# A change to a kernel

A Trainium2 kernel in raw Bass. Each change is traced through the code before it is run; then its result is given, and at the end why.

## The inputs

From the reference program:

~~~python
D_MODEL = 1024
BATCH = 1
SEQ = 256
DEPTH = 2
N_HEADS = 16
N_KV_GROUPS = 2
HEADS_PER_GROUP = N_HEADS // N_KV_GROUPS
HEAD_DIM = 64
N_KV_PARTS = 6
N_BRANCH = 3
L_CMP = 32
STRIDE_CMP = 16
L_SLC = 64
N_SEL = 16
WINDOW = 512
Q_CHUNK = 64
CONV_WIDTH = 31
FFN_HIDDEN = -(-(8 * D_MODEL) // (3 * 256)) * 256
EPS = 1e-6
NEG = -1e30
FORCE = 1e9
DEPTH_2 = 1
N_MEM = 256
D_MIX = D_MODEL
ML_HEADS = 4
ML_DH = D_MIX // 2 // ML_HEADS
ML_W = ML_HEADS * ML_DH
ML_CHUNK = 64
CONV_W = 4
FX_HEADS = 8
FX_DH = (D_MIX - ML_W) // FX_HEADS
FX_W = FX_HEADS * FX_DH
Q_BLOCK = 128
X_HEADS = 4
X_DH = D_MODEL // X_HEADS
D_FF = 4 * D_MODEL
IN_SIZES = (2 * ML_W, ML_W, ML_W, ML_HEADS, ML_HEADS, FX_W, FX_W, FX_W, FX_HEADS)
IN_COLS = 4 * ML_W + 2 * ML_HEADS + 3 * FX_W + FX_HEADS
_drawn_inputs = setup_inputs
def setup_inputs(seed=0):
    out = dict(first_inputs(seed))
    for name, value in second_inputs(seed + 1).items():
        if name != "x":
            out[name + "_2"] = value
    return out
def setup_inputs(seed=0):
    import zlib
    import numpy as np
    out = dict(_drawn_inputs(seed))
    spreads = {}
    factors = {'a_ln_b': 3.12,
     'cmp_pos_k': 8.0,
     'b_norm': 4.921,
     'ml_conv_b_2': 8.0,
     'ml_b_i_2': 64.0,
     'ml_b_f_2': 34.936,
     'fx_b_f_2': 26.168,
     'ln_x_2': 5.077,
     'ln_mem_2': 3.583}
    for name, (base, spread) in spreads.items():
        noise = np.random.default_rng([zlib.crc32(name.encode()), seed]).standard_normal(out[name].shape)
        drawn = base * np.exp(spread * noise) if base else spread * noise
        out[name] = __import__('jax').numpy.asarray(drawn.astype(out[name].dtype))
    for name, factor in factors.items():
        out[name] = (out[name] * factor).astype(out[name].dtype)
    return out
~~~

## The kernel

This version passes the check below. Parts that the changes do not touch are left out, as marked.

~~~python
from contextlib import ExitStack
import concourse.bass as bass
from concourse import mybir
F32 = mybir.dt.float32
F32R = mybir.dt.float32r
ACT = mybir.ActivationFunctionType
ALU = mybir.AluOpType
AX = mybir.AxisListType
P = 128
S, D = 256, 1024
TT = S // P
KT = D // P
EPS = 1e-6
# ... lines 14 to 18 left out
HEADS, GROUPS, DH = 16, 2, 64
NCMP = 15
MLH, MLD = 4, 128
FXH = 8
# ... lines 23 to 33 left out
CONV, FFN0, NSA, FFN1, MEM, MID, IN2, CROSS, FF, LAST = range(10)
def build_kernel(nc, a, out):
    col, n = {}, 0
    for name, rows in VECS:
        col[name] = n
# ... lines 39 to 41 left out
    with ctx:
        def sb(name, shape, dt=F32):
            return ctx.enter_context(nc.sbuf_tensor(name, shape, dt))
        def halves(name, shape):
            return sb(name + "_hi", shape, F32R), sb(name + "_lo", shape, F32R)
        def sem(name):
            return ctx.enter_context(nc.semaphore(name))
# ... lines 49 to 57 left out
        PAD = TAPS - 1
# ... lines 59 to 63 left out
        gain_row = sb("gain_row", [P, D])
        gain_ml = sb("gain_ml", [P, MLH * MLD])
        ident = sb("ident", [P, P])
        ones = sb("ones", [P, P])
        mean_w = sb("mean_w", [P, P])
        vecT = sb("vecT", [P, P])
# ... lines 70 to 75 left out
        nhalf = sb("nhalf", [P, 8])
        eps_col = sb("eps_col", [P, 1])
# ... lines 78 to 83 left out
        msq = sb("msq", [P, 20])
# ... lines 85 to 102 left out
        bank = [ctx.enter_context(nc.psum_tensor(f"bank{i}", [P, 512], F32)) for i in range(8)]
        def weights_of(i):
            return pt[:, i % 4, :] if i % 4 < 2 else scaled[:, i % 4 - 2, :]
        def scores_of(i):
            return gain_row[:, 0:800] if i % 4 == 2 else soft[:, min(i % 4, 2), :]
        def fx_weights(i):
            at = 3 * P * (i // 2 % 2)
            return pt[:, i % 2, at:at + 3 * P]
        rows_r = softf[:, 2048:2048 + S]
        pivot, offset, mean, ln_rstd = [softf[:, S * n:S * n + S] for n in range(4, 8)]
        gates_f = gain_row[0:48, 0:S]
        kvs = vf[:, 1536:2048].rearrange("p (b t) -> p b t", b=2)
        vecs = ptf[:, 0:P]
        taps = vf[0:TAPS + TAPS2, 0:D]
        pos = ptf[0:32, 256:512]
        QUAD, NQ = 32, P // 32
        ROUNDS, SPAN = 8, S + 28
        CONV_DVE = [0, 1]
# ... lines 121 to 129 stand in the diff
        at = RING * NQ * SPAN
        quad_w = actf[:, at:at + RING * NQ * ROUNDS * QUAD].rearrange("p (r a j c) -> p r a j c", a=NQ, j=ROUNDS, c=QUAD)
        quad_taps = ptf[:, 512:512 + NQ * KT * ROUNDS].rearrange("p (a f j) -> p a f j", a=NQ, f=KT)
        quad_one = ptf[:, 768:768 + QUAD]
        window = ptf[:, 0:2 * 16 * 2 * NCMP].rearrange("p (b m g n) -> p b m g n", b=2, m=16, g=GROUPS)
# ... lines 135 to 150 left out
        def gate_of(n, i):
            at = HEADS * (1 + n % 2) + i
# ... lines 153 to 180 left out
        quad_built = sem("quad_built")
        quad_loaded = [sem(f"quad_loaded{i}") for i in range(RING)]
        quad_done = sem("quad_done")
        u_stored = [sem(f"u_stored{i}") for i in range(len(CONV_PE))]
# ... lines 185 to 192 left out
        consts_built = sem("consts_built")
# ... lines 194 to 213 left out
        half_copied = sem("half_copied")
        bank_taken = sem("bank_taken")
        glu_done = sem("glu_done")
        conv_out = sem("conv_out")
# ... lines 218 to 225 stand in the diff
        squares_summed = sem("squares_summed")
        pivot_ready = sem("pivot_ready")
        var_ready = sem("var_ready")
        std_ready = sem("std_ready")
        normed = sem("normed")
        silu_ready = sem("silu_ready")
        pads_zero = sem("pads_zero")
# ... lines 233 to 248 left out
        dve_link = sem("dve_link")
# ... lines 250 to 370 left out
        def splitter(emit):
            at = [0]
# ... lines 373 to 409 left out
        def tok(t):
            return slice(P * t, P * t + P)
        block = ctx.enter_context(nc.Block())
        vec_loads, tap_loads, pos_loads = [], [], []
        for name, rows in VECS:
            s = a[name]
            vec_loads.append((vecs[col[name]:col[name] + rows, :],
# ... lines 417 to 420 left out
        for b, name in enumerate(("cmp_pos_k", "cmp_pos_v")):
# ... lines 422 to 425 left out
        def _(sp):
            for t in range(TT):
                sp.dma_start(h[:, t, :], a["x"][0].rearrange("(t p) n -> p t n", p=P)[:, t, :]
                             ).then_inc(x_loaded[t], 16)
# ... lines 430 to 441 stand in the diff
                                 ).then_inc(quad_loaded[slot], 16)
            conv_at = {8: [2], 9: [3], 10: [4], 11: [5], 12: [6, 7]}
            for c, parts in enumerate(chunks):
                for ft in conv_at.get(c, []):
                    shifted_copies(ft)
                if c == max(conv_at):
                    sp.wait_ge(quad_loaded[(len(CONV_PE) - 1) % RING], 16 * NQ * (len(CONV_PE) // RING))
                if c >= RAWS:
                    last = c - RAWS
                    if is_split[last]:
                        sp.wait_ge(*lo_count(last))
                    else:
                        sp.wait_ge(*freed[last])
                for place, src in parts:
                    sp.dma_start(place(raw[c % RAWS]), src).then_inc(raw_loaded[c % RAWS], 16)
            for t in range(TT):
                sp.wait_ge(out_ready, t + 1)
                sp.dma_start(out[0].rearrange("(t p) n -> p t n", p=P)[:, t, :],
                             scaled[:, t, :]).then_inc(out_stored, 16)
            sp.wait_ge(out_stored, 32)
        @block.gpsimd
        def _(pool):
            nc.gpsimd.memset(ident[:, :], 0.0).then_inc(pool_step, 1)
            nc.gpsimd.memset(nhalf[:, :], -0.5).then_inc(pool_step, 1)
            nc.gpsimd.memset(eps_col[:, :], EPS).then_inc(pool_step, 1)
            pool.wait_ge(pool_step, 3)
            nc.gpsimd.affine_select(out=ident[:, :], in_=ident[:, :], compare_op=ALU.not_equal, fill=1.0,
                                    base=0, pattern=[[-1, P]], channel_multiplier=1).then_inc(consts_built, 1)
            for dst, src in pool_loads:
                pool.dma_start(dst, src).then_inc(vecs_loaded_pool, 16)
            def root(k):
                for t in range(TT):
                    c = TT * k + t
                    pool.wait_ge(ss_ready, c + 1)
                    nc.gpsimd.tensor_scalar(msq[:, c:c + 1], ssq[:, c:c + 1], EPS, None,
                                            ALU.add).then_inc(ms_ready, 1)
                    pool.wait_ge(ms_ready, c + 1)
                    nc.gpsimd.tensor_tensor(rstd[:, c:c + 1], msq[:, c:c + 1], nhalf[:, 0:1],
                                            ALU.pow).then_inc(rstd_ready, 1)
            root(CONV)
            nc.gpsimd.memset(mean_w[:, :], 1.0 / D).then_inc(pool_step, 1)
# ... lines 483 to 493 left out
            def mask(m, pattern, base, step):
                nc.gpsimd.affine_select(out=m, in_=m, compare_op=ALU.is_ge, fill=NEG, base=base,
                                        pattern=pattern, channel_multiplier=step).then_inc(consts_built, 1)
            for m in (dist8, causal):
                mask(m[:, 0:P], [[-1, P]], 0, 1)
                mask(m[:, P:3 * P], [[-1, 2 * P]], P, 1)
            mask(dist8c[:, :, :], [[P, 2], [-16, 16]], -31, 1)
            mask(causalT[:, 0:2 * P], [[1, 2 * P]], 0, -1)
# ... lines 502 to 510 stand in the diff
            nc.gpsimd.memset(u[:, 5:8, PAD:PAD + S], 0.0).then_inc(cmp_zero, 1)
            for i in range(HEADS):
                slope = 2.0 ** (-8.0 * (i + 1) / HEADS)
                nc.gpsimd.tensor_scalar(biases[:, i, 0:3 * P], dist8[:, :], slope, None, ALU.mult)
# ... lines 515 to 529 left out
            nc.gpsimd.tensor_scalar(den[:, 4, :], den[:, 3, :], 1.0 / MLD, EPS, ALU.mult,
                                    ALU.add).then_inc(ml_ms, 1)
            pool.wait_ge(ml_ms, 1)
            nc.gpsimd.tensor_tensor(den[:, 5, :], den[:, 4, :], nhalf[:, :], ALU.pow).then_inc(ml_rstd, 1)
# ... lines 534 to 536 left out
        def _(sc):
# ... lines 538 to 555 left out
            def diagonals_of(k):
# ... lines 557 to 560 left out
                for t in range(TT):
                    if k == IN2:
                        sc.wait_ge(rr_ready, 1)
                        scale = rr[:, t:t + 1]
                    else:
                        sc.wait_ge(rstd_ready, TT * k + t + 1)
                        scale = rstd[:, TT * k + t:TT * k + t + 1]
                    nc.scalar.activation(root_diag[:, t, :], ident[:, :], ACT.Copy,
                                         scale=scale).then_inc(root_diag_ready, 1)
            def take_hi(k, which=0, ns=range(4)):
                name, off = gains[k][which]
                for n in ns:
# ... lines 573 to 576 left out
                    for kt in (2 * n, 2 * n + 1):
                        g = col[name] + off + kt
                        x = nc.scalar.activation(xn[0][:, kt, :], bank[n][:, S * (kt % 2):S * (kt % 2) + S], ACT.Copy,
                                                 scale=vecT[:, g:g + 1])
# ... lines 581 to 590 left out
            sc.wait_ge(consts_built, 1)
# ... lines 592 to 601 left out
            def conv_evac(n):
                ft = CONV_PE[n]
                sc.wait_ge(quad_done, n + 1)
                nc.scalar.activation(v[:, ft, :], bank[4 + n % 4][:, 0:S], ACT.Identity,
                                     bias=vecT[:, col["a_dw_b"] + ft:col["a_dw_b"] + ft + 1]
                                     ).then_inc(conv_out, 1)
            def square_about_pivot(j):
                sc.wait_ge(centred, j + 1)
                part = u[:, SQUARES[j], PAD:PAD + S]
                nc.scalar.activation(part, part, ACT.Square).then_inc(squared, 1)
            def small_loads():
                for b, name in enumerate(("phi_k_w2", "phi_v_w2")):
                    sc.dma_start(phi2[:, b, :], a[name]).then_inc(small_loaded, 16)
                sc.dma_start(gain_row[:, :], a["a_pw2_b"].broadcast_to([P, D])).then_inc(bias_loaded, 16)
                sc.wait_ge(pads_zero, 1)
                for b, (name, m) in enumerate((("fx_b_f_2", FXH), ("ml_b_f_2", MLH), ("ml_b_i_2", MLH))):
                    sc.dma_start(gate_bias[0:m, b:b + 1], a[name].rearrange("a n -> n a")).then_inc(small_loaded, 16)
# ... lines 619 to 625 stand in the diff
                sc.wait_ge(up_done, ft + 1)
                if ft >= 4:
                    sc.wait_ge(glu_done, ft - 3)
                nc.scalar.activation(softf[:, S * (ft % 4):S * (ft % 4) + S], bank[ft % 4][:, S:2 * S], ACT.Sigmoid,
# ... lines 630 to 658 stand in the diff
                                         scale=vecT[:, col["a_ln_g"] + ft:col["a_ln_g"] + ft + 1]
                                         ).then_inc(silu_ready, 1)
                    if first or ft % 2:
                        part = (slice(None), slice(ft if first else ft - 1, ft + 1), tok(t))
                        sc.wait_ge(silu_ready, n + 1)
                        nc.scalar.activation(xn[0][part], v[part], ACT.Copy).then_inc(silu_hi, 1)
            def ffn_act(which, between=None):
                stage = f"ffn{which}"
                def copy_gate(ft):
                    b = slice(S * (ft % 4), S * (ft % 4) + S)
                    sc.wait_ge(first_tile, WIDE0[stage] // 2 + ft + 1)
                    nc.scalar.activation(softf[:, b], bank[2 * (ft % 2)][:, 0:S], ACT.Copy).then_inc(half_copied, 1)
                def copy_up(ft):
                    b = slice(S * (ft % 4), S * (ft % 4) + S)
# ... lines 673 to 676 left out
                def silu(ft):
                    b = slice(S * (ft % 4), S * (ft % 4) + S)
                    sc.wait_ge(gate_scaled, FT * which + ft + 1)
                    nc.scalar.activation(softf[:, b], softf[:, b], ACT.Silu).then_inc(gate_act, 1)
                def hidden_hi(ft):
                    b = slice(S * (ft % 4), S * (ft % 4) + S)
                    sc.wait_ge(glu_done, UP0[stage] + ft + 1)
# ... lines 684 to 708 left out
            def nsa_exp(i):
                s = scores_of(i)
                sc.wait_ge(shifted, i + 1)
                for n, piece in enumerate(NSA_PIECES):
                    x = nc.scalar.activation(s[:, piece], s[:, piece], ACT.Exp, scale=-1.0,
                                             bias=nmax[:, i % 2, n:n + 1], accum_out=rsum[:, i % 2, n:n + 1])
                x.then_inc(exp_done, 1)
            through(chunk_of["gates"][0])
            def cmp_exps(g):
                sc.wait_ge(cmp_shifted, g + 1)
                part = cmp_s[:, :, P * g:P * g + P]
                nc.scalar.activation(part, part, ACT.Exp, scale=DH ** -0.5).then_inc(cmp_exp, 1)
# ... lines 721 to 729 left out
            for g in range(GROUPS):
                for e in range(2):
                    at = (2 + g) * NCMP
# ... lines 733 to 735 left out
            for b in range(4):
                if b == 1:
                    sc.wait_ge(gates_turned, 1)
                    for t in range(TT):
                        x = nc.scalar.activation(gates[:, t, :], bank[4][:, S + 48 * t:S + 48 * t + 48], ACT.Sigmoid,
                                                 scale=rstd[:, TT * NSA + t:TT * NSA + t + 1])
# ... lines 742 to 787 left out
            sc.dma_start(gain_row[:, :], a["final_norm"].rearrange("(a n) -> a n", a=1)
                         .broadcast_to([P, D])).then_inc(gains_loaded, 16)
# ... lines 790 to 799 left out
            sc.dma_start(gain_row[:, :], a["ln_f_2"].rearrange("(a n) -> a n", a=1)
                         .broadcast_to([P, D])).then_inc(last_gain_loaded, 16)
# ... lines 802 to 805 left out
            for ft in range(KT):
                sc.wait_ge(conv4_done, ft + 1)
                nc.scalar.activation(v[:, ft, :], v[:, ft, :], ACT.Silu).then_inc(qk_ready, 1)
            through(chunk_of["ml_o"][1] + 2)
            sc.wait_ge(in2_done, 6)
            for t in range(TT):
                nc.scalar.activation(mlo[:, t, :], bank[6 + t][:, :], ACT.Sigmoid,
                                     scale=rr[:, t:t + 1]).then_inc(mlo_ready, 1)
# ... lines 814 to 833 left out
            def mlstm_exp(i):
# ... lines 835 to 837 left out
                nc.scalar.activation(w[:, S:3 * P], w[:, S:3 * P], ACT.Exp,
                                     bias=rcol[:, 1, i:i + 1]).then_inc(ml_exp, 1)
# ... lines 840 to 845 left out
            def fx_exp(i):
# ... lines 847 to 850 left out
                nc.scalar.activation(s[:, P:3 * P], s[:, P:3 * P], ACT.Exp, scale=-1.0,
                                     bias=nmax[:, i % 2, 1:2],
# ... lines 853 to 865 left out
            for i in range(FXH):
# ... lines 867 to 874 left out
                if i == 1:
                    sc.wait_ge(ml_copied, MLH + 1)
                    nc.scalar.activation(mlsq, num[:, :, 0:MLD], ACT.Square).then_inc(act_link, 1)
# ... lines 878 to 921 left out
            for g in range(D_FF // S):
# ... lines 923 to 931 left out
                sc.wait_ge(glu_done, n + 1)
# ... lines 933 to 940 left out
        def _(ve):
            links = [0]
            def link(x):
                links[0] += 1
                x.then_inc(dve_link, 1)
                ve.wait_ge(dve_link, links[0])
# ... lines 947 to 964 left out
            def add(k, t, c, scale=None):
                ve.wait_ge(acc_done, 4 * residuals.index(k) + ends(k).index((t, c)) + 1)
                part, acc = h[:, t, 512 * c:512 * c + 512], bank[acc_bank(k, t, c)][:, :]
                if scale is None:
                    x = nc.vector.tensor_tensor(part, part, acc, ALU.add)
                else:
                    x = nc.vector.scalar_tensor_tensor(out=part, in0=acc, scalar=scale[:, t:t + 1], in1=part,
                                                       op0=ALU.mult, op1=ALU.add)
                x.then_inc(h_ready, 1)
            def boundary(k, of=None):
                a = added[k]
                last, scale = last_before(a), None
                if of is None:
                    add(a, 0, 0)
                    add(a, 1, 0)
# ... lines 980 to 985 stand in the diff
                    scale = rstd[:, TT * of:TT * of + TT]
                    through(last + 1)
                    add(a, 0, 0, scale)
                    add(a, 1, 0, scale)
                    add(a, 0, 1, scale)
                    take(k, ns=(0, 1))
                    add(a, 1, 1, scale)
                take(k, ns=(2, 3))
                through(last + 3)
            def copy_rows(k):
                ve.wait_ge(r_turned, r_order.index(k) + 1)
# ... lines 997 to 1002 stand in the diff
                nc.vector.memset(quad_u[P - QUAD:P, r, :, SPAN - 1:SPAN], 0.0).then_inc(quad_set, 1)
            ve.wait_ge(pre_turned, 1)
            nc.vector.tensor_copy(vecT[:, :], bank[4][:, 0:P]).then_inc(pre_copied, 1)
            ve.wait_ge(pre_copied, 1)
            through(0)
            take(CONV)
            both = vecT[:, col["ln1_2"]:col["ln1_2"] + KT]
            nc.vector.tensor_tensor(both, both, vecT[:, col["final_norm"]:col["final_norm"] + KT], ALU.mult)
            def glu_pw1(ft):
                through(chunk_of["pw1"][ft] + 2)
                ve.wait_ge(gate_act, ft + 1)
                b = col["a_pw1_b"] + ft
                nc.vector.scalar_tensor_tensor(
                    out=u[:, ft, PAD:PAD + S], in0=bank[ft % 4][:, 0:S], scalar=vecT[:, b:b + 1],
                    in1=softf[:, S * (ft % 4):S * (ft % 4) + S], op0=ALU.add, op1=ALU.mult).then_inc(glu_done, 1)
# ... lines 1018 to 1031 left out
            def quad_weights(n):
                if n >= RING:
                    ve.wait_ge(quad_done, n - RING + 1)
                shape = [P, NQ, ROUNDS, QUAD]
                nc.vector.tensor_tensor(quad_w[:, n % RING, :, :, :],
                                        quad_taps[:, :, CONV_PE[n], :].unsqueeze(3).broadcast_to(shape),
                                        quad_one[:, :].unsqueeze(1).unsqueeze(1).broadcast_to(shape),
                                        ALU.mult).then_inc(quad_built, 1)
            def about_pivot(j):
                part = u[:, SQUARES[j], PAD:PAD + S]
                for n, ft in enumerate(CONV_PE):
                    if ft in range(KT)[SQUARES[j]]:
                        ve.wait_ge(conv_out, n + 1)
# ... lines 1045 to 1062 stand in the diff
                    ve.wait_ge(pivot_ready, 1)
                    about_pivot(0)
                for ft in CONV_DVE:
                    tap, dst, src = tapT[:, ft, j:j + 1], v[:, ft, :], u[:, ft, j:j + S]
                    b = col["a_dw_b"] + ft
                    if j == 0:
                        ve.wait_ge(glu_done, ft + 1)
                        x = nc.vector.tensor_scalar(dst, src, tap, vecT[:, b:b + 1], ALU.mult, ALU.add)
                    else:
                        ve.wait_ge(conv_link, tap_done[ft])
                        x = nc.vector.scalar_tensor_tensor(out=dst, in0=src, scalar=tap, in1=dst,
                                                           op0=ALU.mult, op1=ALU.add)
# ... lines 1075 to 1080 left out
            ve.wait_ge(conv_dve, 2)
            about_pivot(1)
            def add_to(dst, src):
                link(nc.vector.tensor_tensor(dst, dst, src, ALU.add))
            def squares(ft, n=1):
# ... lines 1086 to 1149 stand in the diff
                silu_low(g, 1)
# ... lines 1151 to 1160 stand in the diff
                    nc.vector.tensor_scalar(memraw[:, t, :], memraw[:, t, :], rstd[:, TT * MEM + t:TT * MEM + t + 1],
                                            None, ALU.mult).then_inc(mem_scaled, 1)
            def glu(which, between=None):
                stage = f"ffn{which}"
                def columns(ft):
                    return slice(S * (ft % 4), S * (ft % 4) + S)
                def sum_halves(dst, ft, j):
                    n = WIDE0[stage] + 2 * ft + j + 1
                    ve.wait_ge(half_copied, n)
                    nc.vector.tensor_tensor(dst, bank[2 * (ft % 2) + j][:, S:2 * S], dst, ALU.add).then_inc(bank_taken, 1)
# ... lines 1171 to 1174 left out
                def hidden(ft):
# ... lines 1176 to 1178 left out
                    nc.vector.tensor_tensor(ptf[:, b], ptf[:, b], softf[:, b], ALU.mult).then_inc(glu_done, 1)
# ... lines 1180 to 1197 left out
            ve.wait_ge(bias_added, TT)
# ... lines 1199 to 1207 left out
            for b in range(2):
                for q in range(2):
                    for g in range(GROUPS):
# ... lines 1211 to 1213 left out
                        for part in range(2):
                            ms = slice(8 * part, 8 * part + 8)
                            nc.vector.tensor_tensor(window[DH * q:DH * q + DH, b, ms, g, :], kv[:, :, part:part + NCMP],
                                                    pos_q[:, ms].unsqueeze(2).broadcast_to([DH, 8, NCMP]),
                                                    ALU.add).then_inc(window_ready, 1)
# ... lines 1219 to 1238 left out
            ve.wait_ge(consts_built, 9)
# ... lines 1240 to 1245 left out
            def nsa_shift(i):
# ... lines 1247 to 1250 left out
                for n, piece in enumerate(NSA_PIECES):
                    t, branch = n // 2, n % 2
                    if t == 0:
                        src, bias = bank[i % 2][:, piece], biases[:, i, 0:P]
                    else:
                        src, bias = bank[2 + i % 2][:, S * branch:S * branch + S], biases[:, i, P:3 * P]
                    x = nc.vector.tensor_tensor_reduce(out=scores_of(i)[:, piece], in0=src, in1=bias,
                                                       scale=-DH ** -0.5, scalar=3e38, op0=ALU.add, op1=ALU.min,
                                                       accum_out=nmax[:, i % 2, n:n + 1])
                x.then_inc(shifted, 1)
            def nsa_inverse(i):
# ... lines 1262 to 1264 left out
                nc.vector.reciprocal(rcol[:, i % 2, 0:4], rsum[:, i % 2, 0:4]).then_inc(inverse_ready, 1)
# ... lines 1266 to 1285 left out
            def cmp_shift(g):
# ... lines 1287 to 1295 left out
                nc.vector.tensor_tensor(s, s, top.unsqueeze(3).broadcast_to([P, TT, 8, 16]),
                                        ALU.subtract).then_inc(cmp_shifted, 1)
            def cmp_weigh(g):
# ... lines 1299 to 1301 left out
                share = cmp_stat[:, 2 + g, 0:16].rearrange("p (t h) -> p t h", t=TT)
# ... lines 1303 to 1386 left out
            nc.vector.tensor_scalar(pick, none.broadcast_to([P, FXH]), 0.0, None, ALU.mult).then_inc(term_zero, 1)
            ve.wait_ge(term_zero, 1)
            for n in range(3):
                at = slice(32 * n, 32 * n + FXH)
# ... lines 1391 to 1421 left out
            nc.vector.tensor_scalar(row[:, 4:6, :], row[:, 2:4, :], 1.0, None, ALU.add).then_inc(rows_done, 1)
# ... lines 1423 to 1481 left out
            def fx_shift(i):
# ... lines 1483 to 1487 left out
                nc.vector.tensor_tensor_reduce(out=s[:, 0:P], in0=b[:, 0:P], in1=causal[:, 0:P],
                                               scale=-DH ** -0.5, scalar=3e38, op0=ALU.add, op1=ALU.min,
                                               accum_out=nmax[:, i % 2, 0:1])
                nc.vector.tensor_tensor_reduce(out=s[:, P:3 * P], in0=b[:, P:3 * P], in1=causal[:, P:3 * P],
                                               scale=-DH ** -0.5, scalar=3e38, op0=ALU.add, op1=ALU.min,
# ... lines 1493 to 1532 left out
            for i in range(FXH):
# ... lines 1534 to 1540 left out
                if i == FXH - 1:
                    for t in range(TT):
                        ve.wait_ge(o_hi, HEADS // 2 + FXH // 2 + t)
                        less_hi(xn[1][:, 0:MLH, tok(t)], bank[2 * t][:, :].rearrange("p (h c) -> p h c", h=MLH),
                                xn[0][:, 0:MLH, tok(t)]).then_inc(ml_ready, 1)
# ... lines 1546 to 1590 left out
            for g in range(D_FF // S):
# ... lines 1592 to 1594 left out
                if g == 0:
                    for j in range(2):
                        at = slice(S * j, S * j + S)
# ... lines 1598 to 1603 left out
                x.then_inc(glu_done, 1)
# ... lines 1605 to 1618 left out
        def _(te):
            mm = nc.tensor.matmul
# ... lines 1621 to 1777 left out
            te.wait_ge(consts_built, 1)
            def turn_vecs():
                te.wait_ge(vecs_loaded, 16 * len(act_loads))
                te.wait_ge(vecs_loaded_pool, 16 * len(pool_loads))
                nc.tensor.transpose(bank[4][:, 0:P], vecs, ident[:, :]).then_inc(pre_turned, 1)
# ... lines 1783 to 1802 left out
            def conv(n):
                slot = n % RING
                te.wait_ge(quad_built, n + 1)
                if n == 2:
                    te.wait_ge(pre_copied, 3)
                te.wait_ge(quad_loaded[slot], 16 * NQ * (n // RING + 1))
                if n >= 4:
                    te.wait_ge(conv_out, n - 3)
                for j in range(ROUNDS):
                    for q in range(NQ):
                        x = mm(bank[4 + n % 4][QUAD * q:QUAD * q + QUAD, 0:S], quad_w[:, slot, q, j, :],
                               quad_u[:, slot, q, 4 * j:4 * j + S], start=j == 0, stop=j == ROUNDS - 1)
                x.then_inc(quad_done, 1)
            for ft in range(KT):
                feature_pair("pw1", ft, ft % 4, (glu_done, ft - 3) if ft >= 4 else None,
                             xn_before[CONV] if ft == 0 else None)
                if ft == 0:
                    turn_taps()
                if ft == 1:
# ... lines 1822 to 1829 stand in the diff
            te.wait_ge(glu_done, 5)
            for n, ft in enumerate(PIVOT):
                te.wait_ge(conv_out, n + 1)
# ... lines 1833 to 1866 stand in the diff
                for t in range(TT):
                    for half in range(2):
                        if len(parts) == half:
                            parts.append(weights("pw2", half, 4))
# ... lines 1871 to 1876 stand in the diff
                        if half:
                            x.then_inc(acc_done, 1)
                        elif t:
                            used(c, x)
                for half in range(2):
                    c, w = weights("pw2", 2 + half, 4)
                    for t in range(TT):
                        x = tokens(bank[acc_bank(FFN0, t, 1)][:, :], w, ALL, t, 4 * half, 4 * half + 4)
                        if half:
                            x.then_inc(acc_done, 1)
                    if half == 0:
                        used(c, x)
                        turn_half(FFN0, 0)
# ... lines 1890 to 1931 left out
            def cmp_scores(g):
                te.wait_ge(q_ready, 2 * g + 2)
                for p in range(4 * g, 4 * g + 4):
                    for t in range(TT):
                        at = P * t + 32 * (p % 4)
# ... lines 1937 to 1945 left out
            for b in range(4):
# ... lines 1947 to 1961 left out
                if b == 0:
# ... lines 1963 to 1973 left out
                    for g in range(GROUPS):
                        for e in range(2):
                            at = S + P * g + DH * e
# ... lines 1977 to 1995 left out
            def nsa_pv(p):
# ... lines 1997 to 2013 left out
                mm(bank[6 + p % 2][:, 0:S], cmp_v[j, g, :], cmp_t[j, g, :], start=False, stop=True).then_inc(pv_done, 2)
# ... lines 2015 to 2064 left out
            def mlstm_score(i):
# ... lines 2066 to 2070 left out
                mm(s[:, S:3 * P], v[:, 4 + i, P:S], v[:, i, P:S], start=True, stop=True).then_inc(ml_score, 1)
            def mlstm_pv(i):
# ... lines 2073 to 2081 left out
                mm(dst[:, MLV:2 * MLV], p[:, S:3 * P], mlv[:, 1, i, :], start=False, stop=True).then_inc(ml_num, 1)
# ... lines 2083 to 2108 left out
            def fx_scores(j):
# ... lines 2110 to 2114 left out
                for cols, tokens_in, keys in ((slice(0, P), tok(0), slice(0, P)), (slice(P, 3 * P), tok(1), slice(0, S))):
# ... lines 2116 to 2118 left out
                    for e in range(2):
                        at = 2 * j + e
# ... lines 2121 to 2201 left out
            def x_pv(i):
                te.wait_ge(pt_second, HEADS + FXH + i + 1)
                for half in range(2):
                    at = S * i + P * half
# ... lines 2206 to 2242 left out
~~~

## The check

Each version is built for the chip and then run in the instruction-level simulator with its race detector on. The run must end, and the outputs must be finite and agree with the reference within bounds. A version can fail by a data race, a semaphore race, a deadlock, NaN or inf, wrong values, a read of memory that it has not written, or a refusal by the build. The simulator fills memory that was never written with NaN and refuses most reads of bytes that still belong to an earlier tile.

## Change 1, to the kernel above

~~~diff
--- before.py
+++ after.py
@@ -121,9 +121,13 @@
         CONV_PE = [2, 3, 4, 5, 6, 7]
         RING = 3
         PIVOT = CONV_PE[0:3]
-        SQUARES = [slice(2, 5), slice(0, 2), slice(5, 7), slice(7, 8)]
+        SQUARES = [slice(2, 5), slice(0, 2), slice(5, 6)]
         tile_sum = softf[:, 0:S]
-        LAST_BANK = [5, 6]
+        ln_col = sb("ln_col", [P, 2 * TT])
+        minus_first = sb("minus_first", [P, 1])
+        SUMMED = [0, 4]
+        HALVED = [6, 7]
+        HALF_BANK = [[4, 7], [5, 6]]
         NORMED = [[1, 2, 3, 3, 4, 4, 5, 5], [6, 6, 7, 7, 8, 8, 9, 9]]
         u_rows = nc.dram_tensor("u_rows", (KT, P, PAD + S), F32, kind="Internal").ap()
         quad_u = actf[:, 0:RING * NQ * SPAN].rearrange("p (r a x) -> p r a x", a=NQ, x=SPAN)
@@ -218,8 +222,9 @@
         bias_loaded = sem("bias_loaded")
         bias_added = sem("bias_added")
         tiles_summed = sem("tiles_summed")
-        offset_ready = sem("offset_ready")
         offset_squared = sem("offset_squared")
+        inverse_col = sem("inverse_col")
+        inverse_rows = sem("inverse_rows")
         stat_done = sem("stat_done")
         centred = sem("centred")
         squared = sem("squared")
@@ -430,12 +435,15 @@
             def shifted_copies(ft):
                 n = CONV_PE.index(ft)
                 slot = n % RING
+                if n == 5:
+                    sp.wait_ge(glu_done, ft + 1)
+                    sp.dma_start(u_rows[ft], u[:, ft, :]).then_inc(u_stored[n], 16)
                 sp.wait_ge(u_stored[n], 16)
                 if n == 0:
                     sp.wait_ge(quad_set, RING)
                 if n >= RING:
                     sp.wait_ge(quad_done, n - RING + 1)
-                for g in range(NQ):
+                for g in range(NQ if n < 5 else NQ // 2):
                     w = SPAN - (g == NQ - 1)
                     sp.dma_start(quad_u[QUAD * g:QUAD * g + QUAD, slot, :, 0:w],
                                  u_rows[ft].rearrange("(a c) x -> c a x", c=QUAD)[:, :, g:g + w]
@@ -502,9 +510,13 @@
             mask(causalT[:, 2 * P:3 * P], [[1, P]], 0, -1)
             nc.gpsimd.affine_select(out=valid[:, :], in_=valid[:, :], compare_op=ALU.is_ge, fill=0.0,
                                     base=-31, pattern=[[0, 1]], channel_multiplier=1).then_inc(consts_built, 1)
-            for n, ft in enumerate(CONV_PE):
+            for n, ft in enumerate(CONV_PE[0:5]):
                 pool.wait_ge(glu_done, ft + 1)
                 pool.dma_start(u_rows[ft], u[:, ft, :]).then_inc(u_stored[n], 16)
+            for t in range(TT):
+                pool.wait_ge(var_ready, t + 1)
+                nc.gpsimd.tensor_tensor(ln_col[:, TT + t:TT + t + 1], ln_col[:, t:t + 1], nhalf[:, 0:1],
+                                        ALU.pow).then_inc(inverse_col, 1)
             root(FFN0)
             pool.wait_ge(h_ready, h_count(FFN0, 1))
             pool.wait_ge(consts_built, 9)
@@ -619,7 +631,7 @@
                 sc.dma_start(gain_ml[:, :], a["ml_norm_2"].broadcast_to([P, MLH * MLD])).then_inc(gains_loaded, 16)
             for ft in range(KT):
                 through(chunk_of["pw1"][ft] + 2)
-                if ft >= 5:
+                if 5 <= ft < 7:
                     conv_evac(ft - 5)
                 if ft == KT - 1:
                     small_loads()
@@ -630,29 +642,41 @@
                                      bias=vecT[:, col["a_pw1_b"] + 8 + ft:col["a_pw1_b"] + 9 + ft]
                                      ).then_inc(gate_act, 1)
             through(chunk_of["pw2"][2])
-            nc.scalar.activation(msq[:, 18:19], eps_col[:, :], ACT.Sqrt)
+            conv_evac(2)
+            sc.wait_ge(u_stored[5], 16)
+            sc.wait_ge(quad_done, 5 - RING + 1)
+            for g in range(NQ // 2, NQ):
+                w = SPAN - (g == NQ - 1)
+                sc.dma_start(quad_u[QUAD * g:QUAD * g + QUAD, 5 % RING, :, 0:w],
+                             u_rows[7].rearrange("(a c) x -> c a x", c=QUAD)[:, :, g:g + w]
+                             ).then_inc(quad_loaded[5 % RING], 16)
+            nc.scalar.activation(msq[:, 18:19], eps_col[:, :], ACT.Silu)
+            def half_evac(i, t):
+                ft = HALVED[i]
+                sc.wait_ge(quad_done, 5 + 2 * t + i)
+                nc.scalar.activation(v[:, ft, tok(t)], bank[HALF_BANK[i][t]][:, tok(t)], ACT.Identity,
+                                     bias=vecT[:, col["a_dw_b"] + ft:col["a_dw_b"] + ft + 1]).then_inc(conv_out, 1)
+            def half_square(i, t):
+                sc.wait_ge(centred, 4 + 2 * t + i)
+                part = u[:, HALVED[i], PAD + P * t:PAD + P * t + P]
+                nc.scalar.activation(part, part, ACT.Square).then_inc(squared, 1)
+            square_about_pivot(0)
             conv_evac(3)
-            square_about_pivot(0)
-            conv_evac(4)
             square_about_pivot(1)
+            half_evac(0, 0)
             square_about_pivot(2)
-            for t in range(TT):
-                sc.wait_ge(quad_done, 6 + t)
-                nc.scalar.activation(v[:, 7, tok(t)], bank[LAST_BANK[t]][:, tok(t)], ACT.Identity,
-                                     bias=vecT[:, col["a_dw_b"] + 7:col["a_dw_b"] + 8]).then_inc(conv_out, 1)
-            for t in range(TT):
-                sc.wait_ge(centred, 4 + t)
-                part = u[:, 7, PAD + P * t:PAD + P * t + P]
-                nc.scalar.activation(part, part, ACT.Square).then_inc(squared, 1)
-            sc.wait_ge(offset_ready, 1)
-            nc.scalar.activation(offset, offset, ACT.Square).then_inc(offset_squared, 1)
-            sc.wait_ge(var_ready, 1)
-            nc.scalar.activation(ln_rstd, ln_rstd, ACT.Sqrt, bias=eps_col[:, :]).then_inc(std_ready, 1)
-            nc.scalar.activation(msq[:, 17:18], eps_col[:, :], ACT.Silu)
+            half_square(0, 0)
+            half_evac(1, 0)
+            half_square(1, 0)
+            half_evac(0, 1)
+            half_square(0, 1)
             for t in range(TT):
                 for ft in range(KT):
                     n = KT * t + ft
                     first = t == 0 and ft < 2
+                    if n == 0:
+                        half_evac(1, 1)
+                        half_square(1, 1)
                     sc.wait_ge(normed, NORMED[t][ft])
                     nc.scalar.activation(v[:, ft, tok(t)], v[:, ft, tok(t)], ACT.Silu,
                                          bias=vecT[:, col["a_ln_b"] + ft:col["a_ln_b"] + ft + 1],
@@ -980,6 +1004,9 @@
                     through(last + 1)
                     take(k, ns=(0, 1))
                     through(last + 2)
+                    if k == FFN0:
+                        add_bias(1)
+                        ve.wait_ge(bias_added, 2 * TT)
                     add(a, 0, 1)
                     add(a, 1, 1)
                 else:
@@ -997,6 +1024,8 @@
                 link(nc.vector.tensor_copy(rows_r, bank[7][:, 0:S]))
             def by_rows_r(dst, src, f):
                 return nc.vector.tensor_tensor(dst, src, rows_r.unsqueeze(1).broadcast_to([P, f, S]), ALU.mult)
+            ve.wait_ge(consts_built, 1)
+            nc.vector.tensor_scalar(minus_first[:, :], ident[:, 0:1], -1.0, None, ALU.mult)
             nc.vector.memset(gate_bias[:, :], 0.0).then_inc(pads_zero, 1)
             nc.vector.memset(u[:, :, 0:PAD], 0.0).then_inc(pads_zero, 1)
             for r in range(RING):
@@ -1045,18 +1074,20 @@
                         ve.wait_ge(u_stored[n], 16)
                 nc.vector.tensor_tensor(part, v[:, SQUARES[j], :], pivot.unsqueeze(1).broadcast_to(
                     [P, len(range(KT)[SQUARES[j]]), S]), ALU.subtract).then_inc(centred, 1)
-            glu_at = {1: 2, 4: 3, 8: 4, 13: 5, 19: 6, 26: 7}
+            glu_at = {1: 2, 4: 3, 8: 4, 13: 5, 19: 6, 23: 7}
             ve.wait_ge(glu_done, 2)
             taps_done, tap_done = 0, {}
             for j in range(TAPS):
                 if j in glu_at:
                     glu_pw1(glu_at[j])
-                    quad_weights(glu_at[j] - 2)
+                    if glu_at[j] < 7:
+                        quad_weights(glu_at[j] - 2)
                     if glu_at[j] == 3:
                         ve.wait_ge(pre_turned, 3)
                         nc.vector.tensor_copy(posT[:, :, :].rearrange("p b l -> p (b l)"),
                                               bank[6][:, 0:64]).then_inc(pre_copied, 1)
                 if j == 28:
+                    quad_weights(5)
                     ve.wait_ge(stat_done, 1)
                     nc.vector.tensor_scalar(pivot, bank[0][:, 0:S], KT / len(PIVOT), None,
                                             ALU.mult).then_inc(pivot_ready, 1)
@@ -1086,64 +1117,73 @@
                 return u[:, ft:ft + n, PAD:PAD + S]
             link(nc.vector.tensor_tensor(tile_sum, v[:, 0, :], v[:, 1, :], ALU.add))
             ve.wait_ge(conv_out, 4)
-            add_to(tile_sum, v[:, CONV_PE[3], :])
             about_pivot(2)
-            nc.vector.tensor_tensor(tile_sum, tile_sum, v[:, CONV_PE[4], :], ALU.add).then_inc(tiles_summed, 1)
+            nc.vector.tensor_tensor(tile_sum, tile_sum, v[:, CONV_PE[3], :], ALU.add).then_inc(tiles_summed, 1)
+            def half_about_pivot(i, t):
+                ve.wait_ge(conv_out, 5 + 2 * t + i)
+                ve.wait_ge(u_stored[4 + i], 16)
+                nc.vector.tensor_tensor(u[:, HALVED[i], PAD + P * t:PAD + P * t + P], v[:, HALVED[i], tok(t)],
+                                        pivot[:, tok(t)], ALU.subtract).then_inc(centred, 1)
             ve.wait_ge(squared, 2)
             add_to(squares(0, 2), squares(2, 2))
-            def last_about_pivot(t):
-                ve.wait_ge(conv_out, 6 + t)
-                ve.wait_ge(u_stored[5], 16)
-                nc.vector.tensor_tensor(u[:, 7, PAD + P * t:PAD + P * t + P], v[:, 7, tok(t)], pivot[:, tok(t)],
-                                        ALU.subtract).then_inc(centred, 1)
+            half_about_pivot(0, 0)
+            add_to(squares(0), squares(1))
             ve.wait_ge(squared, 3)
-            add_to(squares(0, 2), squares(5, 2))
-            last_about_pivot(0)
-            nc.vector.tensor_tensor(squares(0), squares(0), squares(1), ALU.add).then_inc(squares_summed, 1)
-            last_about_pivot(1)
+            nc.vector.tensor_tensor(squares(0), squares(0), squares(5), ALU.add).then_inc(squares_summed, 1)
+            share = len(PIVOT) / KT
+            def offset_of(t):
+                ve.wait_ge(stat_done, 2 + 2 * t)
+                part = offset[:, tok(t)]
+                link(nc.vector.scalar_tensor_tensor(out=part, in0=pivot[:, tok(t)], scalar=share - 1.0,
+                                                    in1=bank[2][:, tok(t)], op0=ALU.mult, op1=ALU.add))
+                nc.vector.tensor_tensor(part, part, part, ALU.mult).then_inc(offset_squared, 1)
+            def mean_of(t):
+                link(nc.vector.scalar_tensor_tensor(out=mean[:, tok(t)], in0=pivot[:, tok(t)], scalar=share,
+                                                    in1=bank[2][:, tok(t)], op0=ALU.mult, op1=ALU.add))
+            def variance_of(t):
+                ve.wait_ge(stat_done, 3 + 2 * t)
+                nc.vector.tensor_scalar(ln_col[:, t:t + 1], bank[t ^ 1][:, 0:1], 0.0, EPS, ALU.max,
+                                        ALU.add).then_inc(var_ready, 1)
             def centre(g, t):
                 part = v[:, 2 * g:2 * g + 2, tok(t)]
                 link(nc.vector.tensor_tensor(part, part, mean[:, tok(t)].unsqueeze(1).broadcast_to([P, 2, P]),
                                              ALU.subtract))
-            ve.wait_ge(stat_done, 2)
-            share = len(PIVOT) / KT
-            nc.vector.scalar_tensor_tensor(out=offset, in0=pivot, scalar=share - 1.0, in1=bank[2][:, 0:S],
-                                           op0=ALU.mult, op1=ALU.add).then_inc(offset_ready, 1)
-            link(nc.vector.scalar_tensor_tensor(out=mean, in0=pivot, scalar=share, in1=bank[2][:, 0:S],
-                                                op0=ALU.mult, op1=ALU.add))
-            ve.wait_ge(stat_done, 3)
-            ve.wait_ge(offset_squared, 1)
-            link(nc.vector.tensor_tensor(ln_rstd, bank[1][:, 0:S], offset, ALU.subtract))
-            nc.vector.tensor_scalar(ln_rstd, ln_rstd, 0.0, None, ALU.max).then_inc(var_ready, 1)
-            centre(0, 0)
-            def inverse(t):
-                link(nc.vector.reciprocal(ln_rstd[:, tok(t)], ln_rstd[:, tok(t)]))
+            def tiles_of(g, t):
+                return [slice(2 * g, 2 * g + 2)] if g or t else [slice(0, 1), slice(1, 2)]
             def normalise(g, t):
-                tiles = [slice(2 * g, 2 * g + 2)] if g or t else [slice(0, 1), slice(1, 2)]
-                for fts in tiles:
+                ve.wait_ge(inverse_rows, t + 1)
+                for fts in tiles_of(g, t):
                     part = v[:, fts, tok(t)]
-                    scale = ln_rstd[:, tok(t)].unsqueeze(1).broadcast_to([P, fts.stop - fts.start, P])
+                    scale = bank[3][:, tok(t)].unsqueeze(1).broadcast_to([P, fts.stop - fts.start, P])
                     nc.vector.tensor_tensor(part, part, scale, ALU.mult).then_inc(normed, 1)
             def silu_low(g, t):
-                tiles = [slice(2 * g, 2 * g + 2)] if g or t else [slice(0, 1), slice(1, 2)]
-                for fts in tiles:
+                for fts in tiles_of(g, t):
                     part = (slice(None), fts, tok(t))
                     ve.wait_ge(silu_hi, NORMED[t][fts.stop - 1])
                     less_hi(xn[1][part], v[part], xn[0][part]).then_inc(silu_lo, 1)
-            ve.wait_ge(std_ready, 1)
-            inverse(0)
+            half_about_pivot(1, 0)
+            offset_of(0)
+            mean_of(0)
+            centre(0, 0)
+            variance_of(0)
+            half_about_pivot(0, 1)
+            centre(1, 0)
             normalise(0, 0)
-            centre(1, 0)
+            half_about_pivot(1, 1)
             normalise(1, 0)
-            for g in range(4):
-                silu_low(g, 0)
-                if g + 2 < 4:
-                    centre(g + 2, 0)
-                    normalise(g + 2, 0)
-                if g == 2:
-                    inverse(1)
-                    centre(0, 1)
-                    normalise(0, 1)
+            silu_low(0, 0)
+            offset_of(1)
+            centre(2, 0)
+            normalise(2, 0)
+            silu_low(1, 0)
+            mean_of(1)
+            variance_of(1)
+            centre(3, 0)
+            normalise(3, 0)
+            silu_low(2, 0)
+            centre(0, 1)
+            silu_low(3, 0)
+            normalise(0, 1)
             centre(1, 1)
             normalise(1, 1)
             for g in range(4):
@@ -1151,10 +1191,14 @@
                 if g + 2 < 4:
                     centre(g + 2, 1)
                     normalise(g + 2, 1)
-            ve.wait_ge(bias_loaded, 16)
-            for t in range(TT):
-                nc.vector.tensor_tensor(h[:, t, :], h[:, t, :], gain_row[:, :], ALU.add).then_inc(bias_added, 1)
             through(chunk_of["pw2"][2])
+            def add_bias(c):
+                ve.wait_ge(bias_loaded, 16)
+                for t in range(TT):
+                    part = slice(512 * c, 512 * c + 512)
+                    nc.vector.tensor_tensor(h[:, t, part], h[:, t, part], gain_row[:, part], ALU.add
+                                            ).then_inc(bias_added, 1)
+            add_bias(0)
             def scale_memory():
                 for t in range(TT):
                     ve.wait_ge(rstd_ready, TT * MEM + t + 1)
@@ -1822,8 +1866,9 @@
                     turn_quads()
                 if ft == 2:
                     turn_positions()
-                if 4 <= ft < 7:
+                if 4 <= ft < 6:
                     conv(ft - 4)
+            conv(2)
             def sum_over(b, tile, start, stop):
                 return mm(bank[b][:, 0:S], mean_w[:, :], tile, start=start, stop=stop)
             te.wait_ge(consts_built, 9)
@@ -1833,34 +1878,63 @@
                 x = sum_over(0, v[:, ft, :], n == 0, ft == PIVOT[-1])
             x.then_inc(stat_done, 1)
             conv(3)
-            conv(4)
             te.wait_ge(glu_done, KT)
-            te.wait_ge(pads_zero, 2)
-            te.wait_ge(squared, 1)
-            sum_over(1, u[:, 4, PAD:PAD + S], True, False)
-            te.wait_ge(quad_built, 6)
-            te.wait_ge(quad_loaded[5 % RING], 16 * NQ * (5 // RING + 1))
-            te.wait_ge(conv_out, 3)
-            for t in range(TT):
-                for j in range(ROUNDS):
+            def half_conv(i, t, rounds=range(ROUNDS)):
+                n, b = 4 + i, HALF_BANK[i][t]
+                slot = n % RING
+                if t == 0:
+                    te.wait_ge(quad_built, n + 1)
+                    te.wait_ge(quad_loaded[slot], 16 * NQ * (n // RING + 1))
+                te.wait_ge(conv_out, b - 3)
+                for j in rounds:
                     for q in range(NQ):
                         at = 4 * j + P * t
-                        x = mm(bank[LAST_BANK[t]][QUAD * q:QUAD * q + QUAD, tok(t)], quad_w[:, 5 % RING, q, j, :],
-                               quad_u[:, 5 % RING, q, at:at + P], start=j == 0, stop=j == ROUNDS - 1)
-                x.then_inc(quad_done, 1)
+                        x = mm(bank[b][QUAD * q:QUAD * q + QUAD, tok(t)], quad_w[:, slot, q, j, :],
+                               quad_u[:, slot, q, at:at + P], start=j == 0, stop=j == ROUNDS - 1)
+                if ROUNDS - 1 in rounds:
+                    x.then_inc(quad_done, 1)
+            def rows_mean(i, t):
+                if i == 0:
+                    mm(bank[2][:, tok(t)], mean_w[:, :], tile_sum[:, tok(t)], start=True, stop=False)
+                te.wait_ge(conv_out, 5 + 2 * t + i)
+                x = mm(bank[2][:, tok(t)], mean_w[:, :], v[:, HALVED[i], tok(t)], start=False, stop=i == 1)
+                if i:
+                    x.then_inc(stat_done, 1)
+            def column_square(t, ft):
+                return mm(bank[t ^ 1][:, 0:1], u[:, ft, PAD + P * t:PAD + P * t + P], mean_w[:, 0:1],
+                          start=ft == 0, stop=False)
+            def half_columns(i, t):
+                te.wait_ge(squared, 4 + 2 * t + i)
+                column_square(t, HALVED[i])
+            def column_offset(t):
+                te.wait_ge(offset_squared, t + 1)
+                mm(bank[t ^ 1][:, 0:1], offset[:, tok(t)], minus_first[:, :], start=False,
+                   stop=True).then_inc(stat_done, 1)
+            def spread_inverse(t):
+                te.wait_ge(inverse_col, t + 1)
+                mm(bank[3][:, tok(t)], ln_col[:, TT + t:TT + t + 1].broadcast_to([P, P]), ident[:, :], start=True,
+                   stop=True).then_inc(inverse_rows, 1)
+            half_conv(0, 0)
+            half_conv(1, 0)
             te.wait_ge(tiles_summed, 1)
-            sum_over(2, tile_sum, True, False)
-            for t in range(TT):
-                te.wait_ge(conv_out, 6 + t)
-                x = mm(bank[2][:, tok(t)], mean_w[:, :], v[:, 7, tok(t)], start=False, stop=t == TT - 1)
-            x.then_inc(stat_done, 1)
+            rows_mean(0, 0)
+            half_conv(0, 1, range(4))
+            rows_mean(1, 0)
             te.wait_ge(squares_summed, 1)
-            sum_over(1, u[:, 0, PAD:PAD + S], False, False)
-            for t in range(TT):
-                te.wait_ge(squared, 4 + t)
-                x = mm(bank[1][:, tok(t)], mean_w[:, :], u[:, 7, PAD + P * t:PAD + P * t + P], start=False,
-                       stop=t == TT - 1)
-            x.then_inc(stat_done, 1)
+            for ft in SUMMED:
+                column_square(0, ft)
+            half_columns(0, 0)
+            half_conv(0, 1, range(4, ROUNDS))
+            half_columns(1, 0)
+            column_offset(0)
+            half_conv(1, 1, range(4))
+            for ft in SUMMED:
+                column_square(1, ft)
+            rows_mean(0, 1)
+            half_conv(1, 1, range(4, ROUNDS))
+            spread_inverse(0)
+            half_columns(0, 1)
+            rows_mean(1, 1)
             te.wait_ge(small_loaded, 16 * 5)
             def conv_product():
                 parts = [weights("pw2", 0, 4)]
@@ -1871,6 +1945,11 @@
                         c, w = parts[half]
                         for q in range(4):
                             kt = 4 * half + q
+                            if t == 0 and kt == 2:
+                                half_columns(1, 1)
+                                column_offset(1)
+                            if t == 0 and kt == 6:
+                                spread_inverse(1)
                             te.wait_ge(silu_lo, NORMED[t][kt])
                             x = mm3(bank[acc_bank(FFN0, t, 0)][:, :], part(xn, ALL, kt, tok(t)), part(w, ALL, q, ALL),
                                     kt == 0, kt == KT - 1)
~~~

### Trace

1. Hunks in order.
- Names: `SQUARES[2]` becomes tile 5; new `ln_col`, `minus_first`, `SUMMED`, `HALVED = [6, 7]`, `HALF_BANK = [[4, 7], [5, 6]]`.
- Semaphores: `offset_ready` goes; `inverse_col`, `inverse_rows` come.
- SP: stores `u_rows[7]` itself, loads only g = 0, 1 for n = 5.
- Pool: five stores; `pow` on `ln_col` after `var_ready`.
- ACT: `conv_evac(2)` after the loop; loads g = 2, 3 of slot 2; `half_evac`, `half_square`; Sqrt removed.
- DVE `boundary`: `add_bias(1)` for FFN0. DVE start: `minus_first`. `glu_at` 26 to 23; `quad_weights(5)` at j = 28.
- DVE norm: per-token-tile offset, mean, variance; `normalise` reads bank 3. `add_bias(0)`.
- PE: `conv(2)` after the loop; half convolutions; mean in bank 2; variance columns in banks 1 and 0; `spread_inverse` in bank 3; t = 1 tail inside `conv_product`.

2. Counts. `quad_done`: conv 0..3 give 1..4; PE finishes (0,0)=5, (1,0)=6, (0,1)=7, (1,1)=8, matching `5 + 2t + i`. ACT evacuates in the order (0,0), (1,0), (0,1), (1,1), so `conv_out` is 5..8. `centred` is 1..3 from `about_pivot`, then 4..7 in that DVE order; `squared` likewise. `stat_done`: pivot 1, `rows_mean(1,0)` 2, `column_offset(0)` 3, `rows_mean(1,1)` 4, `column_offset(1)` 5, matching `2 + 2t` and `3 + 2t`.

3. `quad_loaded[2]`. n = 2 adds 64; n = 5 adds 32 from SP and 32 from ACT, both after `quad_done >= 3`, which follows PE's wait for 64. PE waits 128, the full total. SP waits `16 * 4 * 2 = 128` at `c == 12`, also the full total. No partial value is waited on. ACT's loads need `u_stored[5]`, issued by SP at c = 12 before that wait, so SP does not block them.

4. Can SP's new `glu_done >= 8` wait cycle? At c = 12, `shifted_copies(6)` needs `quad_done >= 2` (conv 1 at ft = 5). Then `glu_done >= 8` needs `glu_pw1(7)`, which runs `through(chunk_of["pw1"][7] + 2)`. In the passing code `u_stored[5]` at the same SP position already required `glu_done >= 8` through Pool, so the dependency is not new. ACT waits `u_stored[5]` after `through(chunk_of["pw2"][2])`; the chunk numbers are left out, so whether that chunk is at or beyond 12 cannot be computed. If it were 12 or later, ACT would wait for a chunk SP loads only after `quad_loaded[2] >= 128`, which needs ACT's two DMAs: a cycle. In the passing code the same `through` on ACT preceded `conv_evac(3)`, while SP at c = 12 needed only `quad_done >= 3`, which does not constrain it. With `conv_at` placing tile ft at c = ft + 6 and eight pw1 chunks followed by four pw2 chunks, `pw2[2]` fits at 10 if numbering starts at 0; the lines are left out, so this stays open.

5. Half-convolution banks. (0,0) bank 4 waits `conv_out >= 1`; (1,0) bank 5, `>= 2`; (0,1) bank 7, `>= 4`; (1,1) bank 6, `>= 3`. These are the evacuations of conv 0, 1, 3, 2 from exactly those banks. Splitting rounds interleaves only with banks 0, 1 and 2, so no `start` clears an open group's bits.

6. Bank 2, where the Trainium skill (PSUM — Partial Sum Buffer) says engines collide per bank and quadrant even on disjoint columns. DVE reads `bank[2][:, tok(0)]` in `offset_of(0)` and then in `mean_of(0)`. PE next writes bank 2 in `rows_mean(0, 1)`: `mm(bank[2][:, tok(t)], mean_w, tile_sum..., start=True)`, issued before that function's `conv_out` wait. PE's waits before it: `column_offset(0)` waits `offset_squared >= 1`, raised by the squaring in `offset_of(0)`, which comes before `mean_of(0)` on DVE. `half_conv(1, 1, range(4))` waits `conv_out >= 3`; `column_square(1, ft)` waits for nothing. Earlier, `half_columns(1, 0)` waits `squared >= 5`, from `centred` 5, which is `half_about_pivot(1, 0)`, also before `mean_of(0)`. Nothing PE has observed comes from DVE at or after `mean_of(0)`. `variance_of(0)` reaches PE only through `inverse_col` in `spread_inverse(0)`, after `rows_mean(0, 1)`. Conversely `mean_of(0)` waits for nothing from that matmul. So DVE's read of bank 2 columns 0..127 and PE's write to columns 128..255 across all 128 partitions are unordered: a bank conflict, in structure on every schedule. In time, PE has sixteen small matmuls and two column matmuls between them, so the read probably ends first; the second matmul of `rows_mean(0, 1)` waits `conv_out >= 7`, whose chain runs through ACT's `half_square(1,0)` (`centred` 5) and adds nothing.

7. Bank 3. `spread_inverse(1)` writes `tok(1)` at t = 0, kt = 6. DVE reads `tok(0)` in `normalise(0..3, 0)`. PE has waited `silu_lo >= NORMED[0][5] = 4`, which is `silu_low(2, 0)`, placed after `normalise(3, 0)` on DVE; that `less_hi` follows `silu_hi >= 4`. `normalise(3,0)` is earlier on the same FIFO queue, and it carries `normed` 5. The order is covered through DVE's program order. `spread_inverse(0)` follows `glu_done >= 8`, so pw1's bank 3 readers are done.

8. Variance banks. t = 0 uses bank 1, t = 1 bank 0. `column_square(1, 0)` writes bank 0 with `start`; the DVE pivot read of bank 0 at j = 28 precedes `squares_summed`, which PE waited for. The group in bank 0 stays open until kt = 2 of `conv_product`; `acc_bank(FFN0, 0, 0)` is left out, so a clash with it, or with unread bank 2, cannot be checked.

9. Values. After the adds, `u[0]` = tiles 0+2+1+3+5; `SUMMED` adds tile 4; halves add 6 and 7: all eight. `offset` rows are equal over partitions, and `minus_first` picks row 0 with -1, giving E[(v-p)²] - offset². Mean: `share * pivot` covers tiles 2..4; `tile_sum` covers 0, 1, 5. `(max(var,0)+EPS)^-0.5` spread by lhsT broadcast times `ident` gives out[m, n] = inv[n]. `u[:, 4]` is ordered by `squared >= 4`. `tile_sum`'s second add follows `link`, with `conv_out >= 4` and `u_stored[3]` in `about_pivot(2)`.

10. `minus_first` is written with no increment; PE reads it far later after many DVE-raised semaphores, and `link` waits intervene. The broadcast stationary operand with step 0 has no printed precedent on PE; for fp32 the Trainium skill does not say. `add_bias` is a name in the enclosing function, defined before `boundary(FFN0)` is called; `bias_added >= 4` precedes `add(a, 0, 1)`, and the old `bias_added >= TT` wait is met by `add_bias(0)`.

11. Cycle check at the tail. ACT at n = 0 runs `half_evac(1,1)` and `half_square(1,1)` (`centred` 7) before Silu; DVE issues `half_about_pivot(1,1)` after `normalise(0,0)`, which needs `spread_inverse(0)`, needing only `variance_of(0)`. `offset_of(1)` needs `rows_mean(1,1)` (`conv_out` 8), before `conv_product`. kt = 2 needs `offset_of(1)`, which follows `silu_low(0,0)`. No cycle.

12. Weighing. Counts, values and waits close. The one printed fault is step 6: `mean_of(0)` reading bank 2 unordered with `rows_mean(0, 1)` writing other columns of it. It is reported if the detector tracks banks by happens-before; if it tracks bytes or real overlap, the version passes. The forecast is a bank-conflict race, with a pass second.

Verdict before the run: it fails with a data race (chance of passing: 42 in 100).

### Result

The version failed with a data race.

~~~text
PsumBankConflict: PSUM bank conflict (core 0): PE WRITE(bank2) and the earlier DVE READ(bank2) both use PSUM bank 2, partitions 0-31, and nothing orders them: the earlier instruction is DVE instruction #124 and engine PE is only synchronized with DVE instructions through #123.
Prior Instruction I-2530 : DVE TensorScalarPtr out=[dt.float32@soft_set+1536:[[2400, 128], [1, 128]]] in=[dt.float32@soft_set+1024:[[2400, 128], [1, 128]], 0.375, dt.float32@bank2_set:[[512, 128], [1, 128]]] op0=AluOpType.mult reverse0=False op1=AluOpType.add reverse1=False apply_transpose=False is_tensor_scalar_addr=False is_scalar_tensor_tensor=True is_tensor_tensor_scan=False negate_second_output=False  update:S[dve_link]++1
Current Instruction I-5007 :  PE Matmult out=[dt.float32@bank2_set+128:[[512, 128], [1, 128]]] in=[dt.float32@soft_set+128:[[2400, 128], [1, 128]], dt.float32@mean_w_set:[[128, 128], [1, 128]]] start_tensor_calc=True stop_tensor_calc=False tile_size=(128, 128) tile_position=(0, 0) 
~~~

## Trying a fix

Step 6 found it: instruction #124 is `mean_of(0)`, scalar 0.375, reading bank 2 columns 0..127. PE's write at `bank2_set+128` opens `rows_mean(0, 1)`. PE knows DVE only through #123, the squaring that raises `offset_squared`. Both reads of the bank must precede that squaring.

~~~diff
--- before.py
+++ after.py
@@ -1139,4 +1139,5 @@
                 nc.vector.tensor_tensor(part, part, part, ALU.mult).then_inc(offset_squared, 1)
             def mean_of(t):
+                ve.wait_ge(stat_done, 2 + 2 * t)
                 link(nc.vector.scalar_tensor_tensor(out=mean[:, tok(t)], in0=pivot[:, tok(t)], scalar=share,
                                                     in1=bank[2][:, tok(t)], op0=ALU.mult, op1=ALU.add))
@@ -1163,6 +1164,6 @@
                     less_hi(xn[1][part], v[part], xn[0][part]).then_inc(silu_lo, 1)
             half_about_pivot(1, 0)
+            mean_of(0)
             offset_of(0)
-            mean_of(0)
             centre(0, 0)
             variance_of(0)
~~~

`mean_of(0)` now waits for `stat_done >= 2` and reads bank 2 before the squaring that PE awaits in `column_offset(0)`, ahead of `rows_mean(0, 1)`. No count changes, and the added wait repeats one already needed, so no cycle arises. `mean_of(1)` follows the last statistics write to bank 2. The remaining risk is a fault the first one hid, likely in `acc_bank`, chunk order or the broadcast stationary operand. Chance of passing: 77 in 100.

The patched version passed the check.

The pass confirms the cause. The patch cures it: both t = 0 reads of bank 2 come before the increment PE already awaits, at the cost of one more DVE instruction before that squaring. "Both reads of the bank must precede that squaring" is too strong: a PE wait before `rows_mean(0, 1)` for an increment raised by `mean_of(0)` would also do. In `mean_of(1)` the added wait is redundant, as `offset_of(1)` already waited. The patched version was not run on a chip.

## Why change 1 failed

The rule is in the message and in the Trainium skill (PSUM — Partial Sum Buffer): two engines in one bank and quadrant collide even on disjoint columns. The original kernel finished all bank 2 writes of the mean before `stat_done >= 2` released the reads. A chip would be harmed whenever the two overlap (not run): that page reports a collision error and wrong read data.

The trace in hindsight. The verdict was right, and step 6 decided it with the exact pair. One sentence of step 9 is false: `column_square(0, 4)` reads `u[:, 4]` before `half_columns(0, 0)` waits `squared >= 4`. That read is ordered by `squares_summed >= 1`, which DVE raises after its wait `squared >= 3`. Step 4 is wrong in two details: `conv_at` puts tile 7 at c = 12, which is not ft + 6, and SP at c = 12 in the passing code also waited for `u_stored[5]`, not only for `quad_done >= 3`. Step 6 miscounts the matmuls after PE's wait for `offset_squared >= 1`: the one in `column_offset(0)` itself also comes before `rows_mean(0, 1)`, so there are three column matmuls beside the sixteen. Step 11 says that `spread_inverse(0)` needs only `variance_of(0)`, but it also follows `rows_mean(0, 1)` on PE, which waits `conv_out >= 7`; the chain behind that wait comes before `normalise(0, 0)` on DVE, so there is still no cycle.

Step 12's doubt is settled: the message reports banks by ordering, on disjoint columns. Step 4's possible cycle rested on left-out chunk numbers and a guessed index; step 8 on the left-out `acc_bank`; step 10 left the broadcast stationary operand open. The patched version leaves all those lines as they were, with the t = 1 mean still in bank 2, and passes. In the simulator they are therefore no fault; nothing follows for the chip.

To carry over. When a statistic in one PSUM bank is split into per-tile column halves and the halves are pipelined, list every reader of the first half and check that for each reading engine some wait of PE before it writes the second half counts, directly or through another engine's wait, an increment on that engine's last read or on a later compute instruction or drain of that engine. Disjoint columns in the same bank and quadrant do not separate the engines.
